# A change to a kernel

A Trainium2 kernel in Tile for eight cores. Each change is traced through the code before it is run; then its result is given, and at the end why.

## The inputs

From the reference program:

~~~python
D_MODEL = 1024
BATCH = 1
SEQ = 1024
DEPTH = 1
RET_HEADS = 4
RET_DK = 128
RET_DV = 256
RET_CHUNK = 128
SWA_HEADS = 8
SWA_KV_HEADS = 2
SWA_DH = 64
WINDOW = 128
D_FF = 4 * D_MODEL
EPS = 1e-6
RET_QK = RET_HEADS * RET_DK
RET_V = RET_HEADS * RET_DV
SWA_Q = SWA_HEADS * SWA_DH
SWA_KV = SWA_KV_HEADS * SWA_DH
IN_SPLITS = (RET_QK, RET_QK, RET_V, RET_V, SWA_Q, SWA_KV, SWA_KV, D_MODEL, D_MODEL)
D_IN = sum(IN_SPLITS)
SPLIT_IDX = tuple(int(i) for i in np.cumsum(IN_SPLITS)[:-1])
MIX_WIDTH = D_MODEL
POOL_WIDTH = MIX_WIDTH // 2
POOL_WINDOWS = (2, 4, 8, 16)
N_POOL_GROUPS = len(POOL_WINDOWS)
POOL_GROUP_WIDTH = POOL_WIDTH // N_POOL_GROUPS
ATTN_WIDTH = MIX_WIDTH - POOL_WIDTH
HEAD_DIM = 64
N_HEADS = ATTN_WIDTH // HEAD_DIM
IN_WIDTH = POOL_WIDTH + 3 * ATTN_WIDTH + N_HEADS
D_FF_2 = 4 * D_MODEL
BLOCK_Q = 128
LN_EPS = 1e-5
NEG_INF = -1e30
ALPHA = float((2.0 * DEPTH) ** 0.25)
BETA = float((8.0 * DEPTH) ** -0.25)
_drawn_inputs = setup_float32
def setup_float32(seed=0):
    out = dict(first_inputs(seed))
    for name, value in second_inputs(seed + 1).items():
        if name != "x":
            out[name + "_2"] = value
    return out
def setup_float32(seed=0):
    import zlib
    import numpy as np
    out = dict(_drawn_inputs(seed))
    spreads = {}
    factors = {'post_mix_norm': 3.557,
     'pre_mlp_norm': 4.133,
     'post_mlp_norm': 4.521,
     'b_f_2': 4.328,
     'pool_scale_2': 3.191,
     'ln2_b_2': 2.667}
    for name, (base, spread) in spreads.items():
        noise = np.random.default_rng([zlib.crc32(name.encode()), seed]).standard_normal(out[name].shape)
        drawn = base * np.exp(spread * noise) if base else spread * noise
        out[name] = __import__('jax').numpy.asarray(drawn.astype(out[name].dtype))
    for name, factor in factors.items():
        out[name] = (out[name] * factor).astype(out[name].dtype)
    return out
def setup_inputs():
    return {k: jnp.asarray(v).astype(jnp.bfloat16) for k, v in setup_float32(0).items()}
~~~

## The kernel

This version passes the check below. Parts that the changes do not touch are left out, as marked.

~~~python
import numpy as np
import ml_dtypes
from concourse import mybir
import concourse.bass as bass
from concourse.libnrt import CoreAddress
from concourse.replica_groups import get_dma_mask_from_physical, logical_to_physical_core_id
BF = mybir.dt.bfloat16
F32 = mybir.dt.float32
AF = mybir.ActivationFunctionType
ALU = mybir.AluOpType
AX = mybir.AxisListType
G8 = [list(range(8))]
EPS = 1e-6
LN_EPS = 1e-5
ALPHA = float(2.0 ** 0.25)
NEG = -1e30
WINS = (2, 4, 8, 16)
def input_shard_spec():
    ax = ("core_a", "core_b", "hbm")
    return {
        "w_up": (None, None, ax),
        "w_down": (None, ax, None),
        "w_mlp1_2": (None, None, ax),
        "w_mlp2_2": (None, ax, None),
        "sinks": (None, ax),
    }
def _tables():
    bf = ml_dtypes.bfloat16
    i = np.arange(128)
    ident = np.eye(128, dtype=np.float32)
    mqk = np.where(i[None, :] > i[:, None], NEG, 0.0).astype(np.float32)
    mkq = np.ascontiguousarray(mqk.T)
    common = np.concatenate([ident, mqk, mkq], axis=1).astype(bf)
    tri = (i[:, None] <= i[None, :]).astype(np.float32)
    ones = np.ones((128, 128), np.float32)
    fcommon = np.concatenate([tri, ones], axis=1)
    percore_f = np.zeros((8, 128, 131), np.float32)
    percore_b = np.zeros((8, 128, 512 + 1024), np.float32)
    k = np.arange(256)
# ... lines 40 to 65 left out
def kernel(tc, ins, outs):
    nc = tc.nc
    out = outs[0]
    common, fcommon, percore_f, percore_b = _tables()
    t_common = nc.inline_tensor(common, name="t_common")
    t_fcommon = nc.inline_tensor(fcommon, name="t_fcommon")
    t_pf = nc.inline_tensor(percore_f.reshape(8 * 128, 131), name="t_pf")
    t_pb = nc.inline_tensor(percore_b.reshape(8 * 128, 1536), name="t_pb")
    V, S, P, T = nc.vector, nc.scalar, nc.gpsimd, nc.tensor
    sp = nc.sync
    with tc.sbuf_pool(name="sb", bufs=1) as sb, tc.psum_pool(name="pa", bufs=2) as pa, tc.psum_pool(name="pb", bufs=4) as pb, tc.manual_schedule(engines={mybir.EngineType.PE, mybir.EngineType.DVE, mybir.EngineType.Activation}):
        def psA(name, shape=(128, 1024), dt=F32):
            return pa.tile(list(shape), dt, tag="A", name=name)
        def psB(name, shape=(128, 512), dt=F32):
            return pb.tile(list(shape), dt, tag="B", name=name)
        def st(name, shape, dt=BF, tag=None):
            return sb.tile(list(shape), dt, name=name, tag=tag or name)
        def dep(later, earlier, sync=True):
            tc.add_manual_dep(later.ins, earlier.ins.name, mybir.DependencyInfo(
                mybir.DependencyClass.Sync if sync else mybir.DependencyClass.NoSync, mybir.DependencyReason.DATA), reason="order")
        def load(dst, src, after=None, eng=None):
            d = (eng or sp).dma_start(out=dst, in_=src)
            if after is not None:
                dep(d, after)
            return d
        def table_set(name):
            S.preload_act_table_set(name)
        def bvec(name, src, n=1024, eng=None, tag=None, after=None):
            t = st("bv_" + name, [128, n], tag=tag)
            load(t[:], src.partition_broadcast(128), after, eng)
            return t
        def rsqrt(o, i, scale, epst):
            S.activation(out=o, in_=i, func=AF.Ln, scale=scale, bias=epst)
            S.activation(out=o, in_=o, func=AF.Exp, scale=-0.5)
        def allgather(name, mine, tag):
            ev = [st(f"{name}{j}", [128, 8] + list(m.shape[1:]), tag=f"{tag}{j}") for j, m in enumerate(mine)]
            with tc.collective(replica_groups=G8, shared_outs=[e[:] for e in ev], sems=len(ev)) as cc:
                for j, (e, m) in enumerate(zip(ev, mine)):
                    n = cc.remote_dma_broadcast_einops(e[:], m[:], remote_sem=cc.sems[j], repeat="R p k t -> S p R k t")
                    cc.wait_inc(cc.sems[j], n, acquire=[e[:]])
            return ev
        def alltoall(name, srcs, dsts):
            with tc.collective(replica_groups=G8, shared_outs=[d[:] for d in dsts], sems=len(dsts)) as cc:
                for j, (s_, d) in enumerate(zip(srcs, dsts)):
                    n = cc.remote_dma_broadcast_einops(d[:], s_[:], remote_sem=cc.sems[j], rearrange="R p S f -> S p R f")
                    cc.wait_inc(cc.sems[j], n, acquire=[d[:]])
        def tpiece(name, j, src, tag, big=False, eng=None):
            p = (psA if big else psB)(f"{name}_ps{j}", (128, 2, 128), BF)
            t = st(f"{name}{j}", [128, 2, 128], tag=f"{tag}{j}")
            for kk in range(2):
                T.transpose(out=p[:, kk, :], in_=src[:, kk * 128:(kk + 1) * 128], identity=ident)
            return t, (V.tensor_copy(out=t[:], in_=p[:]) if eng is V else S.copy(out=t[:], in_=p[:]))
        def tpieces(name, src, n, tag=None):
            return [tpiece(name, j, src[:, j * 256:(j + 1) * 256], tag or name)[0] for j in range(n)]
        wcount = [0]
        def warmup(n):
            wcount[0] += 1
            w_ = psA(f"warm{wcount[0]}")
            for _ in range(n):
                T.matmul(w_[:, 0:512], onesb[:], wrm[:], start=True, stop=True)
        Q4 = [slice(q * 256, (q + 1) * 256) for q in range(4)]
# ... lines 127 to 133 left out
        onesb = st("onesb", [128, 128])
# ... lines 135 to 144 left out
        def xk(k):
            return xT[k // 2][:, k % 2, :]
        def xblk(k, r):
            return xT[k // 2][:, k % 2, r * 128:(r + 1) * 128]
        def wslice(dst, off, n, o, after=None):
            load(dst[:, :, o:o + n], w_in[:, :, bass.ds(off, n)], after)
        def xload(k):
            return sp.dma_start_transpose(out=xr[k // 2][:, k % 2, :], in_=ins["x"][0][:, k * 128:(k + 1) * 128])
        gcol = st("gcol", [128, 8])
        S.dma_start(out=gcol[:], in_=ins["pre_mix_norm"][0].rearrange("(k p) -> p k", p=128))
        cm = st("cm", [128, 384])
        S.dma_start(out=cm[:], in_=t_common[:])
        ident, mqk, mkq = cm[:, 0:128], cm[:, 128:256], cm[:, 256:384]
# ... lines 158 to 169 left out
            m0 = xload(k)
        pf = st("pf", [128, 131], F32)
        pbt = st("pbt", [128, 1536])
        fc = st("fc", [128, 256], F32)
        sinkb = st("sinkb", [128, 1])
        sink = st("sink", [128, 1], F32)
        wslice(wv, pid * 128 + 1024, 128, 0)
# ... lines 177 to 191 left out
        x0 = st("x0", [128, 1024])
# ... lines 193 to 195 left out
        gpost = bvec("gpost", ins["post_mix_norm"][0])
        gpo = bvec("gpo", ins["post_mlp_norm"][0])
        bfv = bvec("bfv", ins["b_f_2"][0], 8)
        load(fc[:], t_fcommon[:])
        gpmc = st("gpmc", [128, 8])
        load(gpmc[:], ins["pre_mlp_norm"][0].rearrange("(k p) -> p k", p=128))
        warmup(12)
        gcf = st("gcf", [128, 8], F32)
        V.tensor_copy(out=gcf[:], in_=gcol[:])
# ... lines 205 to 214 left out
        def prj_mm(k, b):
            for h in range(2):
                o_ = prj[b][:, h * 512:(h + 1) * 512] if b < 2 else prs[h][:]
                T.matmul(o_, wq[:, k, b * 128:(b + 1) * 128], xk(k)[:, h * 512:(h + 1) * 512], start=(k == 0), stop=(k == 7))
        for k, b in [(0, 0), (1, 0), (0, 1), (1, 1), (2, 0), (2, 1), (3, 0), (3, 1), (0, 2), (1, 2), (2, 2), (3, 2)] + [(k, b) for k in range(4, 7) for b in (2, 0, 1)] + [(7, 2), (7, 0)]:
            prj_mm(k, b)
        V.tensor_copy(out=sink[:], in_=sinkb[:])
# ... lines 222 to 231 left out
        qks = st("qks", [128, 1024])
        ksT = st("ksT", [64, 1024])
        qsT = qks[0:64]
        def qks_ev(h):
            hs = slice(h * 512, (h + 1) * 512)
            V.tensor_tensor(out=qks[:, hs], in0=prs[h][:], in1=R0B[:, hs], op=ALU.mult)
            V.tensor_scalar(out=ksT[:, hs], in0=qks[64:128, hs], scalar1=0.125, scalar2=None, op0=ALU.mult)
        qks_ev(0)
        V.tensor_copy(out=kT[:], in_=prj[1][:])
        qks_ev(1)
        vt = st("vt", [128, 8, 128])
# ... lines 243 to 248 left out
        def pv_mm(r2):
            p = psB(f"pv{r2}", (128, 2, 256))
            if r2 == 0:
                for r in range(8):
                    T.matmul(p[:, 0, 192 + r:193 + r], acc[:, r * 128:(r + 1) * 128], onesb[:, 0:1], start=True, stop=True)
            for rr in range(2):
                for k in range(8):
                    T.matmul(p[:, rr, 0:192], xblk(k, 2 * r2 + rr), wv[:, k, :], start=(k == 0), stop=(k == 7))
            return p
        def vt_ev(p, r2):
            V.tensor_tensor(out=vt[:, 2 * r2:2 * r2 + 2, :], in0=p[:, :, 0:128], in1=r0q[:, 2 * r2:2 * r2 + 2].unsqueeze(2).broadcast_to([128, 2, 128]), op=ALU.mult)
        def vst_ev(p, r2):
            for rr in range(2):
                S.activation(out=vst[:, 2 * r2 + rr, 0:64], in_=p[:, rr, 128:192], func=AF.Copy, scale=r0t[:, 2 * r2 + rr:2 * r2 + rr + 1])
        S.copy(out=qT[:], in_=prj[0][:])
        pv0 = pv_mm(0)
        S.activation(out=r0q[:], in_=pv0[:, 0, 192:200], func=AF.Ln, scale=1.0 / 1024, bias=eps6[:])
        S.activation(out=r0t[:], in_=r0q[:], func=AF.Exp, scale=-0.5)
        S.activation(out=r0q[:], in_=r0q[:], func=AF.Exp, scale=-1.0)
# ... lines 268 to 291 left out
        def sw_exp(i2):
            for ii in range(4):
                i = i2 * 4 + ii
                S.activation(out=psw[:, i, :], in_=sw[i2][:, ii, :], func=AF.Exp, bias=nm[:, i:i + 1])
        sw_exp(0)
        ptile = st("ptile", [128, 8, 128])
# ... lines 298 to 303 left out
        kdec = st("kdec", [128, 8, 128])
# ... lines 305 to 307 left out
        S.activation(out=kdec[:], in_=pk[:], func=AF.Copy, scale=pf[:, 128:129])
        sw_exp(1)
        S.activation(out=es[:], in_=nm[:], func=AF.Exp, bias=sink[:])
        ss = st("ss", [128, 1], F32)
        S.activation(out=st("jk0", [128, 1024], tag="junk")[:], in_=x0[:], func=AF.Square, accum_out=ss[:])
# ... lines 313 to 321 left out
        def scan(lo, hi):
            for n in range(lo, hi):
                if n == 0:
                    V.tensor_copy(out=stf[:, 0, :], in_=kv[:, 0, :])
                else:
                    V.scalar_tensor_tensor(out=stf[:, n, :], in0=stf[:, n - 1, :], scalar=pf[:, 130:131], in1=kv[:, n, :], op0=ALU.mult, op1=ALU.add)
        pswT = st("pswT", [128, 8, 2, 128], tag="pt0")
        def sw_t(i4):
            pt = psB(f"pt{i4}", (128, 4, 2, 128), BF)
            for ii in range(4):
                for j in range(2):
                    T.transpose(out=pt[:, ii, j, :], in_=psw[:, i4 * 4 + ii, j * 128:(j + 1) * 128], identity=ident)
            if i4 == 0:
                V.tensor_copy(out=pswT[:, 0:4], in_=pt[:])
            else:
                S.copy(out=pswT[:, 4:8], in_=pt[:])
# ... lines 338 to 340 left out
        V.tensor_copy(out=stb[:], in_=stf[:])
        sw_t(1)
        sg_s = st("sg_s", [128, 8, 128])
        def g_part(r2):
            p = psB(f"pg{r2}", (128, 2, 128))
            for rr in range(2):
                for k in range(8):
                    T.matmul(p[:, rr, :], xblk(k, 2 * r2 + rr), wg[:, k, 0:128], start=(k == 0), stop=(k == 7))
            t = st(f"th{r2}", [128, 2, 128], tag=f"th{r2 % 2}")
            for rr in range(2):
                S.activation(out=t[:, rr, :], in_=p[:, rr, :], func=AF.Tanh, scale=r0h[:, 2 * r2 + rr:2 * r2 + rr + 1])
            V.scalar_tensor_tensor(out=sg_s[:, 2 * r2:2 * r2 + 2, :], in0=t[:], scalar=1.0, in1=p[:], op0=ALU.add, op1=ALU.mult)
# ... lines 353 to 359 left out
        V.tensor_tensor(out=den[:], in0=pvs[:, :, 64], in1=es[:], op=ALU.add)
        V.reciprocal(out=den[:], in_=den[:])
        sw_s = st("sw_s", [128, 8, 64])
        V.tensor_tensor(out=sw_s[:], in0=pvs[:, :, 0:64], in1=den[:].unsqueeze(2).broadcast_to([128, 8, 64]), op=ALU.mult)
# ... lines 364 to 369 left out
        o_s = st("o_s", [128, 8, 128])
        V.tensor_tensor(out=o_s[:], in0=po[:], in1=r0o[:].unsqueeze(2).broadcast_to([128, 8, 128]), op=ALU.mult)
# ... lines 372 to 383 left out
        def gt_part(r2):
            p = psB(f"pgt{r2}", (128, 2, 256))
            for rr in range(2):
                for k in range(8):
                    T.matmul(p[:, rr, :], xblk(k, 2 * r2 + rr), wg[:, k, 128:384], start=(k == 0), stop=(k == 7))
            for rr in range(2):
                S.activation(out=gt_s[:, 2 * r2 + rr, :], in_=p[:, rr, :], func=AF.Tanh, scale=r0h[:, 2 * r2 + rr:2 * r2 + rr + 1])
# ... lines 391 to 397 left out
        V.tensor_scalar(out=rst[:], in0=rst[:], scalar1=r0[:], scalar2=None, op0=ALU.mult)
        table_set("exp_and_others")
        gt_part(1)
        on = st("on", [128, 1024], tag="xrow")
# ... lines 402 to 414 left out
        V.tensor_copy(out=gpmf[:], in_=gpmc[:])
        def rms_bias(name, spt, c=None):
            b_ = st(name + "b", [128, 1], F32)
            V.tensor_tensor(out=b_[:], in0=spt[0][:], in1=spt[1][:], op=ALU.add)
            V.tensor_tensor(out=b_[:], in0=b_[:], in1=spt[2][:], op=ALU.add)
            V.tensor_scalar(out=b_[:], in0=b_[:], scalar1=1.0 / 1024 if c is None else c, scalar2=EPS, op0=ALU.mult, op1=ALU.add)
            return b_
        def rms_factor(name, spt, b_, c=None):
            l_ = st(name + "l", [128, 1], F32)
            S.activation(out=l_[:], in_=spt[3][:], func=AF.Ln, scale=1.0 / 1024 if c is None else c, bias=b_[:])
            return l_
        wup1 = st("wup1", [128, 8, 512])
# ... lines 427 to 431 left out
        wdn1 = st("wdn1", [128, 4, 1024])
# ... lines 433 to 442 left out
        V.tensor_scalar(out=sgf[:, 0:1024], in0=gtf[:, 0:1024], scalar1=0.5, scalar2=0.5, op0=ALU.mult, op1=ALU.add)
# ... lines 444 to 461 left out
        yg = st("yg", [128, 1024], F32, tag="f4")
# ... lines 463 to 471 left out
        S.activation(out=r1[:], in_=r1[:], func=AF.Exp, scale=-0.5)
        x1b = st("x1b", [128, 1024], tag="xrow2")
        warmup(6)
        x1T = []
        for q in range(4):
            V.scalar_tensor_tensor(out=x1b[:, Q4[q]], in0=yg[:, Q4[q]], scalar=r1[:], in1=x0[:, Q4[q]], op0=ALU.mult, op1=ALU.add)
            x1T.append(tpiece("x1T", q, x1b[:, Q4[q]], "mT")[0])
        warmup(6)
        x1 = st("x1", [128, 1024], F32, tag="xres0")
        V.scalar_tensor_tensor(out=x1[:], in0=yg[:], scalar=r1[:], in1=x0[:], op0=ALU.mult, op1=ALU.add)
        def mlp_up(name, xTm_, wup, ubias):
            xg_ = allgather(name + "x", xTm_, "xT")
            uT = st(name + "uT", [128, 4, 1024], tag="uT")
            for h in range(2):
                if h == 0:
                    pu = [psB(f"{name}u{f}")[:] for f in range(4)]
                else:
                    pa2 = [psA(f"{name}u{h}{a}", (128, 2, 512)) for a in range(2)]
                    pu = [pa2[f // 2][:, f % 2, :] for f in range(4)]
                for k in range(8):
                    for f in range(4):
                        mk = T.matmul(pu[f], wup[:, k, f * 128:(f + 1) * 128], xg_[k // 2][:, h * 4:(h + 1) * 4, k % 2, :], start=(k == 0), stop=(k == 7))
                if h == 0:
                    mark = mk
                for f in range(4):
                    rl = st(f"{name}rl{h}{f}", [128, 512], tag=f"rl{f}")
                    if ubias is None:
                        S.activation(out=rl[:], in_=pu[f], func=AF.Relu)
                    else:
                        S.activation(out=rl[:], in_=pu[f], func=AF.Relu, bias=ubias[:, f:f + 1])
                    V.tensor_tensor(out=uT[:, f, h * 512:(h + 1) * 512], in0=rl[:], in1=rl[:], op=ALU.mult)
            return uT, mark
        def mlp_down(name, uT, wdn, each):
            part = [st(f"{name}pt{c}", [128, 8, 256], tag=f"pt{c}") for c in range(4)]
            recv = [st(f"{name}rv{c}", [128, 8, 256], tag=f"xT{c}") for c in range(4)]
            for c in range(4):
                for s2 in range(4):
                    p = psB(f"{name}d{c}{s2}", (128, 2, 256))
                    for s in range(2):
                        so = (s2 * 2 + s) * 128
                        for f in range(4):
                            T.matmul(p[:, s, :], uT[:, f, so:so + 128], wdn[:, f, Q4[c]], start=(f == 0), stop=(f == 3))
                    if s2 % 2 == 0:
                        V.tensor_copy(out=part[c][:, s2 * 2:s2 * 2 + 2, :], in_=p[:])
                    else:
                        S.copy(out=part[c][:, s2 * 2:s2 * 2 + 2, :], in_=p[:])
            alltoall(name + "rs", part, recv)
            for c in range(4):
                v = psB(f"{name}v{c}", (128, 256))
                for r in range(8):
                    T.matmul(v[:], ident, recv[c][:, r, :], start=(r == 0), stop=(r == 7))
                each(c, v[:])
        uT1, mC = mlp_up("ma", x1T, wup1, None)
        w2 = ins["w_in_2"][0].rearrange("(k p) n -> p k n", p=128)
        w2a = st("w2a", [128, 8, 1024], tag="r2a")
        w2b = st("w2b", [128, 8, 520], tag="r2b")
        w2c = st("w2c", [128, 8, 512], tag="r2c")
# ... lines 529 to 543 left out
        S.activation(out=st("jk2", [128, 1024], tag="junk")[:], in_=x1[:], func=AF.Square, accum_out=ss2[:])
        lc2 = st("lc2", [128, 1], F32)
        S.activation(out=lc2[:], in_=ss2[:], func=AF.Ln, scale=1.0 / 1024, bias=eps6[:])
        c4 = st("c4", [128, 1], F32)
        S.activation(out=c4[:], in_=lc2[:], func=AF.Exp, scale=-2.0)
        V.tensor_scalar(out=c4[:], in0=c4[:], scalar1=1.0 / 1024, scalar2=None, op0=ALU.mult)
        V.tensor_scalar(out=lc2[:], in0=lc2[:], scalar1=-1.0, scalar2=None, op0=ALU.mult)
        sp3 = [st(f"sp3{q}", [128, 1], F32) for q in range(4)]
        vg = st("vg", [128, 1024], F32, tag="f4")
        t3 = []
        def each1(c, v):
            S.activation(out=st(f"jk3{c}", [128, 256], tag="junk")[:], in_=v, func=AF.Square, accum_out=sp3[c][:])
            if c == 2:
                t3.append(rms_bias("t3_", sp3, c4[:]))
            if c == 3:
                t3[0] = rms_factor("t3_", sp3, t3[0], c4[:])
            V.tensor_tensor(out=vg[:, Q4[c]], in0=v, in1=gpo[:, Q4[c]], op=ALU.mult)
        mlp_down("ma", uT1, wdn1, each1)
        t3 = t3[0]
        S.activation(out=t3[:], in_=t3[:], func=AF.Exp, scale=-0.5, bias=lc2[:])
        x2b = st("x2b", [128, 1024], tag="xrow")
        warmup(6)
        x2T = []
        for q in range(4):
            V.scalar_tensor_tensor(out=x2b[:, Q4[q]], in0=vg[:, Q4[q]], scalar=t3[:], in1=x1[:, Q4[q]], op0=ALU.mult, op1=ALU.add)
            x2T.append(tpiece("x2T", q, x2b[:, Q4[q]], "rowT")[0])
        lf_s = st("lf_s", [128, 8, 1], F32)
        lf_r = st("lf_r", [128, 8, 1], F32)
        qk_s = st("qk_s", [128, 8, 128], tag="stf")
        qk_r = st("qk_r", [128, 8, 128])
        v_s = st("v_s", [128, 8, 66])
        P.memset(v_s[:, :, 64:66], 1.0)
        va = st("va", [128, 8, 66])
        kTa = st("kTa", [67, 1024], tag="kT")
        qTa = st("qTa", [67, 1024], tag="qT")
        P.memset(qTa[64:67, :], 1.0)
        def x2k(k):
            return x2T[k // 2][:, k % 2, :]
        pfl = psA("pfl", (128, 8))
        pq_ = [psB(f"pq{b}", (128, 8, 64)) for b in range(2)]
        for k in range(8):
            T.matmul(pfl[:], x2k(k), w2b[:, k, 512:520], start=(k == 0), stop=(k == 7))
            for b in range(2):
                T.matmul(pq_[b][:].rearrange("p r f -> p (r f)"), x2k(k), w2a[:, k, b * 512:(b + 1) * 512], start=(k == 0), stop=(k == 7))
        fl = st("fl", [128, 8], F32)
        V.tensor_tensor(out=fl[:], in0=pfl[:], in1=bfv[:], op=ALU.add)
        fa = st("fa", [128, 8], F32)
        S.activation(out=fa[:], in_=fl[:], func=AF.Abs)
        S.activation(out=fa[:], in_=fa[:], func=AF.Exp, scale=-1.0)
        S.activation(out=fa[:], in_=fa[:], func=AF.Ln, bias=1.0)
        V.scalar_tensor_tensor(out=lf_s[:].rearrange("p r o -> p (r o)"), in0=fl[:], scalar=0.0, in1=fa[:], op0=ALU.min, op1=ALU.subtract)
        S.activation(out=qk_s[:, :, 0:64], in_=pq_[0][:], func=AF.Copy, scale=0.125)
        V.tensor_copy(out=qk_s[:, :, 64:128], in_=pq_[1][:])
        pvv = psB("pvv", (128, 8, 64))
        for k in range(8):
            T.matmul(pvv[:].rearrange("p r f -> p (r f)"), x2k(k), w2b[:, k, 0:512], start=(k == 0), stop=(k == 7))
        S.copy(out=v_s[:, :, 0:64], in_=pvv[:])
        alltoall("a2a3", [lf_s, qk_s, v_s], [lf_r, qk_r, va])
        u = st("u", [128, 512])
        pu_ = psB("pu", (128, 512))
        for k in range(8):
            T.matmul(pu_[:], x2k(k), w2c[:, k, :], start=(k == 0), stop=(k == 7))
        x2 = st("x2", [128, 1024], F32, tag="xres1")
        V.scalar_tensor_tensor(out=x2[:], in0=vg[:], scalar=t3[:], in1=x1[:], op0=ALU.mult, op1=ALU.add)
        S.copy(out=u[:], in_=pu_[:])
        halo = st("halo", [128, 512])
        with tc.collective(replica_groups=G8, shared_outs=[halo[:]], sems=1) as cc:
            n = cc.remote_dma_broadcast_einops(halo[:], u[112:128, :], remote_sem=cc.sems[0], repeat="R p f -> S (R p) f")
            cc.wait_inc(cc.sems[0], n, acquire=[halo[:]])
        lfr = lf_r[:].rearrange("p r o -> p (r o)")
        pcf = psA("pcf", (128, 8))
        T.matmul(pcf[:], fc[:, 0:128], lfr, start=True, stop=False)
        for m in range(7):
            T.matmul(pcf[:, m + 1:8], fc[:, 128:256], lfr[:, m:m + 1].broadcast_to([128, 7 - m]), start=False, stop=(m == 6))
        ncf = st("ncf", [128, 8], F32)
        V.tensor_scalar(out=ncf[:], in0=pcf[:], scalar1=-1.0, scalar2=None, op0=ALU.mult)
        ka = st("ka", [128, 8, 3])
        rem = st("rem", [128, 8], F32)
        V.tensor_copy(out=ka[:, :, 0], in_=ncf[:])
        V.tensor_tensor(out=rem[:], in0=ncf[:], in1=ka[:, :, 0], op=ALU.subtract)
        V.tensor_copy(out=ka[:, :, 1], in_=rem[:])
        V.tensor_tensor(out=rem[:], in0=rem[:], in1=ka[:, :, 1], op=ALU.subtract)
        V.tensor_copy(out=ka[:, :, 2], in_=rem[:])
        pka = psA("pka", (128, 8, 128), BF)
        for n in range(8):
            T.transpose(out=pka[64:67, n, :], in_=ka[:, n, :], identity=ident)
        V.tensor_copy(out=kTa[64:67, :], in_=pka[64:67].rearrange("p a b -> p (a b)"))
        ptk = psB("ptk", (128, 8, 128), BF)
        for n in range(8):
            mD = T.transpose(out=ptk[0:64, n, :], in_=qk_r[:, n, 64:128], identity=ident)
        V.tensor_copy(out=kTa[0:64, :], in_=ptk[0:64].rearrange("p a b -> p (a b)"))
        ptq = psB("ptq", (128, 8, 128), BF)
        for n in range(8):
            T.transpose(out=ptq[0:64, n, :], in_=qk_r[:, n, 0:64], identity=ident)
        S.copy(out=qTa[0:64, :], in_=ptq[0:64].rearrange("p a b -> p (a b)"))
        wup2 = st("wup2", [128, 8, 512], tag="wup1")
        wdn2 = st("wdn2", [128, 4, 1024], tag="wdn1")
        gl1 = st("gl1", [128, 8])
        bl1 = st("bl1", [128, 8])
        load(gl1[:], ins["ln1_g_2"][0].rearrange("(k p) -> p k", p=128), mC)
        load(bl1[:], ins["ln1_b_2"][0].rearrange("(k p) -> p k", p=128), mC)
        load(wup2[:], ins["w_mlp1_2"][0].rearrange("(k p) n -> p k n", p=128), mD)
        l1g = bvec("l1g", ins["ln1_g_2"][0], tag="bv_gpre", after=mC)
        l1b = bvec("l1b", ins["ln1_b_2"][0], tag="bv_gpost", after=mC)
        l2g = bvec("l2g", ins["ln2_g_2"][0], tag="bv_gpm", after=mC)
        l2b = bvec("l2b", ins["ln2_b_2"][0], tag="bv_gpo", after=mD)
        gl1f = st("gl1f", [128, 8], F32)
        nmx = st("nmx", [128, 8], F32)
        at_s = st("at_s", [128, 8, 64])
        sp_, pp, tpt, ptt, ov = {}, {}, {}, {}, {}
        def s_pass(i):
            p = psA(f"s{i}")
            sp_[i] = p
            w = (i + 1) * 128
            q_ = qTa[:, i * 128:(i + 1) * 128]
            for c0 in range(0, w, 512):
                c1 = min(c0 + 512, w)
                T.matmul(p[:, c0:c1], q_, kTa[:, c0:c1], start=True, stop=(c1 != w))
                if c1 == w:
                    T.matmul(p[:, i * 128:w], ident, mqk, start=False, stop=True)
        def row_max(i):
            V.tensor_reduce(out=nmx[:, i:i + 1], in_=sp_[i][:, 0:(i + 1) * 128], axis=AX.X, op=ALU.max, negate=True)
        def row_exp(i):
            w = (i + 1) * 128
            pp[i] = st(f"pr{i}", [128, 1024], tag=("vt", "ptile", "kdec")[i % 3])
            S.activation(out=pp[i][:, 0:w], in_=sp_[i][:, 0:w], func=AF.Exp, bias=nmx[:, i:i + 1])
        def row_t(i):
            tpt[i] = psB(f"tp{i}", (128, 8, 128), BF)
            for j in range(i + 1):
                T.transpose(out=tpt[i][:, j, :], in_=pp[i][:, j * 128:(j + 1) * 128], identity=ident)
        def row_ev(i, eng):
            ptt[i] = st(f"ptt{i}", [128, 8, 128], tag=("o_s", "sg_s", "qks")[i % 3])
            (S.copy if eng is S else V.tensor_copy)(out=ptt[i][:, 0:i + 1, :], in_=tpt[i][:, 0:i + 1, :])
        def row_pv(i):
            if i % 2:
                ov[i // 2] = psB(f"ov{i // 2}", (128, 2, 128))
            o_ = ov[i // 2]
            for j in range(i + 1):
                T.matmul(o_[:, i % 2, 0:65], ptt[i][:, j, :], va[:, j, 0:65], start=(j == 0), stop=(j == i))
        def norm(b):
            rec = st(f"rec{b}", [128, 2], F32)
            V.reciprocal(out=rec[:], in_=ov[b][:, :, 64])
            V.tensor_tensor(out=at_s[:, 2 * b:2 * b + 2, :], in0=ov[b][:, :, 0:64], in1=rec[:].unsqueeze(2).broadcast_to([128, 2, 64]), op=ALU.mult)
        s_pass(7); row_max(7); s_pass(6); row_max(6)
        row_exp(7); row_exp(6)
        row_t(7); s_pass(5); row_ev(7, S); row_max(5)
        row_t(6); row_ev(6, V); s_pass(4); row_max(4); row_exp(5); row_exp(4)
        row_pv(7); row_t(5); row_ev(5, V); row_pv(6); norm(3)
        s_pass(3); row_max(3); row_t(4); row_ev(4, S); row_exp(3); row_pv(5)
        s_pass(2); row_max(2); row_t(3); row_ev(3, V); row_exp(2); row_pv(4); norm(2)
        s_pass(1); row_max(1); row_t(2); row_ev(2, V); row_exp(1); row_pv(3)
        s_pass(0); row_max(0); row_t(1); row_ev(1, V); row_exp(0); row_pv(2); norm(1)
        mE = row_t(0); row_ev(0, V); row_pv(1); row_pv(0); norm(0)
        at_r = st("at_r", [128, 8, 64])
        alltoall("a2a4", [at_s], [at_r])
        dT = st("dT", [128, 4, 128])
        pd = psB("pd", (128, 4, 128))
        for g in range(4):
            gs = slice(g * 128, (g + 1) * 128)
            T.matmul(pd[:, g, :], u[:, gs], pbt[:, 512 + g * 128:640 + g * 128], start=True, stop=False)
            T.matmul(pd[:, g, :], halo[:, gs], pbt[:, 1024 + g * 128:1152 + g * 128], start=False, stop=True)
        V.tensor_copy(out=dT[:], in_=pd[:])
        pub = psA("pub", (128, 4))
        for f in range(4):
            for k in range(8):
                mF = T.matmul(pub[:, f:f + 1], wup2[:, k, f * 128:(f + 1) * 128], bl1[:, k:k + 1], start=(k == 0), stop=(k == 7))
        ubias = st("ubias", [128, 4], F32)
        load(wdn2[:], ins["w_mlp2_2"][0].rearrange("(k p) n -> p k n", p=128), mF)
        pp_ = psB("pp", (128, 4, 128))
        plT = st("plT", [128, 4, 128])
        for g in range(4):
            T.matmul(pp_[:, g, :], pw[:, g, :], dT[:, g, :], start=True, stop=True)
        for g in range(4):
            S.activation(out=plT[:, g, :], in_=pp_[:, g, :], func=AF.Copy, scale=pscf[:, g:g + 1])
        S.copy(out=ubias[:], in_=pub[:])
        V.tensor_copy(out=gl1f[:], in_=gl1[:])
        mix = [psB(f"mix{q}", (128, 256)) for q in range(4)]
        def mix_q(q, lo, hi):
            for k in range(lo, hi):
                l = plT[:, k, :] if k < 4 else atT[(k - 4) // 2][:, k % 2, :]
                T.matmul(mix[q][:], l, wo2[:, k, Q4[q]], start=(k == 0), stop=(k == 7))
        for q in range(4):
            mix_q(q, 0, 4)
        for k in range(8):
            V.tensor_scalar(out=wup2[:, k, :], in0=wup2[:, k, :], scalar1=gl1f[:, k:k + 1], scalar2=None, op0=ALU.mult)
        atf = at_r[:].rearrange("p r f -> p (r f)")
        atT = [tpiece("atT", j, atf[:, Q4[j]], "swT", True)[0] for j in range(2)]
        z1 = st("z1", [128, 1024], F32, tag="f4")
# ... lines 732 to 737 left out
        V.bn_aggr(out=mv1[:], in_=bs1[:])
        rs1 = st("rs1", [128, 1], F32)
        rsqrt(rs1[:], mv1[:, 1:2], 1.0, eps5[:])
        warmup(8)
        x3n = st("x3n", [128, 1024], tag="xrow2")
        x3T = []
        for q in range(4):
            V.tensor_scalar(out=x3n[:, Q4[q]], in0=z1[:, Q4[q]], scalar1=mv1[:, 0:1], scalar2=rs1[:], op0=ALU.subtract, op1=ALU.mult)
            x3T.append(tpiece("x3T", q, x3n[:, Q4[q]], "mT")[0])
        warmup(6)
        x3 = st("x3", [128, 1024], F32, tag="xres0")
        V.tensor_scalar(out=z1[:], in0=z1[:], scalar1=mv1[:, 0:1], scalar2=rs1[:], op0=ALU.subtract, op1=ALU.mult)
        V.tensor_tensor(out=x3[:], in0=z1[:], in1=l1g[:], op=ALU.mult)
        V.tensor_tensor(out=x3[:], in0=x3[:], in1=l1b[:], op=ALU.add)
# ... lines 752 to 757 left out
        def each2(c, v):
            V.scalar_tensor_tensor(out=z2[:, Q4[c]], in0=x3[:, Q4[c]], scalar=ALPHA, in1=v, op0=ALU.mult, op1=ALU.add)
            V.bn_stats(out=bs2[:, c, :], in_=z2[:, Q4[c]])
        mlp_down("mb", uT2, wdn2, each2)
        mv2 = st("mv2", [128, 2], F32)
        V.bn_aggr(out=mv2[:], in_=bs2[:])
        rs2 = st("rs2", [128, 1], F32)
        rsqrt(rs2[:], mv2[:, 1:2], 1.0, eps5[:])
        of = st("of", [128, 1024], F32, tag="f4")
        ob = [st(f"ob{h}", [128, 512], tag=("xrow", "xrow2")[h]) for h in range(2)]
        V.scalar_tensor_tensor(out=of[:], in0=z2[:], scalar=mv2[:, 0:1], in1=l2g[:], op0=ALU.subtract, op1=ALU.mult)
# ... lines 769 to 771 left out
        with tc.collective(replica_groups=G8, shared_outs=[o_[:] for o_ in oall], sems=2) as cc:
            for arm in tc.SwitchCoreId([mybir.EngineType.Pool], n=128):
                rank = arm.logical % 8
                base = arm.logical - rank
                def route(src_rank):
                    src = logical_to_physical_core_id(base + src_rank, arm.node_id_4)
                    dst = logical_to_physical_core_id(base, arm.node_id_4)
                    return get_dma_mask_from_physical(src, dst)
# ... lines 780 to 782 left out
                if rank == 0:
                    for h in range(2):
                        cc.wait_inc(cc.sems[h], sum(bin(route(r)).count("1") for r in range(8)), acquire=[oall[h][:]])
        for h in range(2):
            sp.dma_start(out=out[0][:, h * 512:(h + 1) * 512].rearrange("(r p) f -> p r f", p=128), in_=oall[h][:])
~~~

## The check

Each version is built for the chip and then run in the instruction-level simulator with its race detector on. The run must end, and the outputs must be finite and agree with the reference within bounds. A version can fail by a data race, a semaphore race, a deadlock, NaN or inf, wrong values, a read of memory that it has not written, or a refusal by the build. The simulator fills memory that was never written with NaN and refuses most reads of bytes that still belong to an earlier tile. Tile gives a tile its slot at its first write; tiles of one tag take their slots in the order in which the code first writes them, while other ready work may be reordered; a deadlock over slots is found when the kernel is built. The race detector takes semaphore waits and drains, with what follows from them, as order. Queue order serves between TensorE's matmuls and transposes, except in the row-tile case below; on another engine it does not order a compute instruction's write after an earlier compute instruction's read, whatever the distance. It also counts as data races, when nothing orders them, two engines on one PSUM bank and 32-partition quadrant, reads included; two matmuls from different row tiles of one tiling mode into one bank and quadrant; and two Pool instructions in which different Q7 cores both read or both write the same 16 partitions, the cores being counted from each operand's start partition. A wait on an engine's compute instruction covers its earlier compute instructions. Most reads of SBUF or PSUM bytes last written under another tensor's name are refused, padding included.

## Change 1, to the kernel above

~~~diff
--- before.py
+++ after.py
@@ -32,8 +32,7 @@
     mkq = np.ascontiguousarray(mqk.T)
     common = np.concatenate([ident, mqk, mkq], axis=1).astype(bf)
     tri = (i[:, None] <= i[None, :]).astype(np.float32)
-    ones = np.ones((128, 128), np.float32)
-    fcommon = np.concatenate([tri, ones], axis=1)
+    fcommon = tri.astype(bf)
     percore_f = np.zeros((8, 128, 131), np.float32)
     percore_b = np.zeros((8, 128, 512 + 1024), np.float32)
     k = np.arange(256)
@@ -170,7 +169,6 @@
             m0 = xload(k)
         pf = st("pf", [128, 131], F32)
         pbt = st("pbt", [128, 1536])
-        fc = st("fc", [128, 256], F32)
         sinkb = st("sinkb", [128, 1])
         sink = st("sink", [128, 1], F32)
         wslice(wv, pid * 128 + 1024, 128, 0)
@@ -196,7 +194,8 @@
         gpost = bvec("gpost", ins["post_mix_norm"][0])
         gpo = bvec("gpo", ins["post_mlp_norm"][0])
         bfv = bvec("bfv", ins["b_f_2"][0], 8)
-        load(fc[:], t_fcommon[:])
+        trib = st("trib", [128, 128])
+        load(trib[:], t_fcommon[:])
         gpmc = st("gpmc", [128, 8])
         load(gpmc[:], ins["pre_mlp_norm"][0].rearrange("(k p) -> p k", p=128))
         warmup(12)
@@ -478,7 +477,7 @@
             x1T.append(tpiece("x1T", q, x1b[:, Q4[q]], "mT")[0])
         warmup(6)
         x1 = st("x1", [128, 1024], F32, tag="xres0")
-        V.scalar_tensor_tensor(out=x1[:], in0=yg[:], scalar=r1[:], in1=x0[:], op0=ALU.mult, op1=ALU.add)
+        mC = V.scalar_tensor_tensor(out=x1[:], in0=yg[:], scalar=r1[:], in1=x0[:], op0=ALU.mult, op1=ALU.add)
         def mlp_up(name, xTm_, wup, ubias):
             xg_ = allgather(name + "x", xTm_, "xT")
             uT = st(name + "uT", [128, 4, 1024], tag="uT")
@@ -490,9 +489,7 @@
                     pu = [pa2[f // 2][:, f % 2, :] for f in range(4)]
                 for k in range(8):
                     for f in range(4):
-                        mk = T.matmul(pu[f], wup[:, k, f * 128:(f + 1) * 128], xg_[k // 2][:, h * 4:(h + 1) * 4, k % 2, :], start=(k == 0), stop=(k == 7))
-                if h == 0:
-                    mark = mk
+                        mark = T.matmul(pu[f], wup[:, k, f * 128:(f + 1) * 128], xg_[k // 2][:, h * 4:(h + 1) * 4, k % 2, :], start=(k == 0), stop=(k == 7))
                 for f in range(4):
                     rl = st(f"{name}rl{h}{f}", [128, 512], tag=f"rl{f}")
                     if ubias is None:
@@ -501,7 +498,7 @@
                         S.activation(out=rl[:], in_=pu[f], func=AF.Relu, bias=ubias[:, f:f + 1])
                     V.tensor_tensor(out=uT[:, f, h * 512:(h + 1) * 512], in0=rl[:], in1=rl[:], op=ALU.mult)
             return uT, mark
-        def mlp_down(name, uT, wdn, each):
+        def mlp_down(name, uT, wdn, each, mid=None):
             part = [st(f"{name}pt{c}", [128, 8, 256], tag=f"pt{c}") for c in range(4)]
             recv = [st(f"{name}rv{c}", [128, 8, 256], tag=f"xT{c}") for c in range(4)]
             for c in range(4):
@@ -516,12 +513,14 @@
                     else:
                         S.copy(out=part[c][:, s2 * 2:s2 * 2 + 2, :], in_=p[:])
             alltoall(name + "rs", part, recv)
+            if mid is not None:
+                mid()
             for c in range(4):
                 v = psB(f"{name}v{c}", (128, 256))
                 for r in range(8):
                     T.matmul(v[:], ident, recv[c][:, r, :], start=(r == 0), stop=(r == 7))
                 each(c, v[:])
-        uT1, mC = mlp_up("ma", x1T, wup1, None)
+        uT1, mU = mlp_up("ma", x1T, wup1, None)
         w2 = ins["w_in_2"][0].rearrange("(k p) n -> p k n", p=128)
         w2a = st("w2a", [128, 8, 1024], tag="r2a")
         w2b = st("w2b", [128, 8, 520], tag="r2b")
@@ -558,17 +557,27 @@
             if c == 3:
                 t3[0] = rms_factor("t3_", sp3, t3[0], c4[:])
             V.tensor_tensor(out=vg[:, Q4[c]], in0=v, in1=gpo[:, Q4[c]], op=ALU.mult)
-        mlp_down("ma", uT1, wdn1, each1)
+        wup2 = st("wup2", [128, 8, 512], tag="wup1")
+        gl1 = st("gl1", [128, 8])
+        bl1 = st("bl1", [128, 8])
+        load(gl1[:], ins["ln1_g_2"][0].rearrange("(k p) -> p k", p=128), mC)
+        load(bl1[:], ins["ln1_b_2"][0].rearrange("(k p) -> p k", p=128), mC)
+        load(wup2[:], ins["w_mlp1_2"][0].rearrange("(k p) n -> p k n", p=128), mU)
+        ubias = st("ubias", [128, 4], F32)
+        def fold_bias():
+            pub = psA("pub", (128, 4))
+            for f in range(4):
+                for k in range(8):
+                    T.matmul(pub[:, f:f + 1], wup2[:, k, f * 128:(f + 1) * 128], bl1[:, k:k + 1], start=(k == 0), stop=(k == 7))
+            S.copy(out=ubias[:], in_=pub[:])
+        mlp_down("ma", uT1, wdn1, each1, fold_bias)
         t3 = t3[0]
         S.activation(out=t3[:], in_=t3[:], func=AF.Exp, scale=-0.5, bias=lc2[:])
         x2b = st("x2b", [128, 1024], tag="xrow")
         warmup(6)
-        x2T = []
-        for q in range(4):
-            V.scalar_tensor_tensor(out=x2b[:, Q4[q]], in0=vg[:, Q4[q]], scalar=t3[:], in1=x1[:, Q4[q]], op0=ALU.mult, op1=ALU.add)
-            x2T.append(tpiece("x2T", q, x2b[:, Q4[q]], "rowT")[0])
-        lf_s = st("lf_s", [128, 8, 1], F32)
-        lf_r = st("lf_r", [128, 8, 1], F32)
+        lf_s = st("lf_s", [128, 8, 4])
+        lf_r = st("lf_r", [128, 8, 4])
+        V.memset(lf_s[:, :, 3:4], 0.0)
         qk_s = st("qk_s", [128, 8, 128], tag="stf")
         qk_r = st("qk_r", [128, 8, 128])
         v_s = st("v_s", [128, 8, 66])
@@ -577,21 +586,39 @@
         kTa = st("kTa", [67, 1024], tag="kT")
         qTa = st("qTa", [67, 1024], tag="qT")
         P.memset(qTa[64:67, :], 1.0)
+        x2T = []
         def x2k(k):
             return x2T[k // 2][:, k % 2, :]
-        pfl = psA("pfl", (128, 8))
+        def x2_piece(q):
+            V.scalar_tensor_tensor(out=x2b[:, Q4[q]], in0=vg[:, Q4[q]], scalar=t3[:], in1=x1[:, Q4[q]], op0=ALU.mult, op1=ALU.add)
+            x2T.append(tpiece("x2T", q, x2b[:, Q4[q]], "rowT", True)[0])
         pq_ = [psB(f"pq{b}", (128, 8, 64)) for b in range(2)]
-        for k in range(8):
+        pfl = psB("pfl", (128, 8))
+        def qk_mm(k):
             T.matmul(pfl[:], x2k(k), w2b[:, k, 512:520], start=(k == 0), stop=(k == 7))
             for b in range(2):
                 T.matmul(pq_[b][:].rearrange("p r f -> p (r f)"), x2k(k), w2a[:, k, b * 512:(b + 1) * 512], start=(k == 0), stop=(k == 7))
+        x2_piece(0)
+        x2_piece(1)
+        qk_mm(0); qk_mm(1)
+        x2_piece(2)
+        qk_mm(2); qk_mm(3)
+        x2_piece(3)
+        for k in range(4, 8):
+            qk_mm(k)
         fl = st("fl", [128, 8], F32)
         V.tensor_tensor(out=fl[:], in0=pfl[:], in1=bfv[:], op=ALU.add)
         fa = st("fa", [128, 8], F32)
         S.activation(out=fa[:], in_=fl[:], func=AF.Abs)
         S.activation(out=fa[:], in_=fa[:], func=AF.Exp, scale=-1.0)
         S.activation(out=fa[:], in_=fa[:], func=AF.Ln, bias=1.0)
-        V.scalar_tensor_tensor(out=lf_s[:].rearrange("p r o -> p (r o)"), in0=fl[:], scalar=0.0, in1=fa[:], op0=ALU.min, op1=ALU.subtract)
+        V.scalar_tensor_tensor(out=fl[:], in0=fl[:], scalar=0.0, in1=fa[:], op0=ALU.min, op1=ALU.subtract)
+        def split3(dst, src, rem):
+            V.tensor_copy(out=dst[:, :, 0], in_=src)
+            V.tensor_tensor(out=rem, in0=src, in1=dst[:, :, 0], op=ALU.subtract)
+            V.tensor_copy(out=dst[:, :, 1], in_=rem)
+            V.tensor_tensor(out=dst[:, :, 2], in0=rem, in1=dst[:, :, 1], op=ALU.subtract)
+        split3(lf_s, fl[:], fa[:])
         S.activation(out=qk_s[:, :, 0:64], in_=pq_[0][:], func=AF.Copy, scale=0.125)
         V.tensor_copy(out=qk_s[:, :, 64:128], in_=pq_[1][:])
         pvv = psB("pvv", (128, 8, 64))
@@ -599,54 +626,39 @@
             T.matmul(pvv[:].rearrange("p r f -> p (r f)"), x2k(k), w2b[:, k, 0:512], start=(k == 0), stop=(k == 7))
         S.copy(out=v_s[:, :, 0:64], in_=pvv[:])
         alltoall("a2a3", [lf_s, qk_s, v_s], [lf_r, qk_r, va])
-        u = st("u", [128, 512])
         pu_ = psB("pu", (128, 512))
-        for k in range(8):
-            T.matmul(pu_[:], x2k(k), w2c[:, k, :], start=(k == 0), stop=(k == 7))
-        x2 = st("x2", [128, 1024], F32, tag="xres1")
-        V.scalar_tensor_tensor(out=x2[:], in0=vg[:], scalar=t3[:], in1=x1[:], op0=ALU.mult, op1=ALU.add)
-        S.copy(out=u[:], in_=pu_[:])
-        halo = st("halo", [128, 512])
-        with tc.collective(replica_groups=G8, shared_outs=[halo[:]], sems=1) as cc:
-            n = cc.remote_dma_broadcast_einops(halo[:], u[112:128, :], remote_sem=cc.sems[0], repeat="R p f -> S (R p) f")
-            cc.wait_inc(cc.sems[0], n, acquire=[halo[:]])
-        lfr = lf_r[:].rearrange("p r o -> p (r o)")
-        pcf = psA("pcf", (128, 8))
-        T.matmul(pcf[:], fc[:, 0:128], lfr, start=True, stop=False)
+        def u_mm(lo, hi):
+            for k in range(lo, hi):
+                T.matmul(pu_[:], x2k(k), w2c[:, k, :], start=(k == 0), stop=(k == 7))
+        u_mm(0, 3)
+        pcf = psA("pcf", (128, 8, 4))
+        T.matmul(pcf[:], trib[:], lf_r[:], start=True, stop=False)
         for m in range(7):
-            T.matmul(pcf[:, m + 1:8], fc[:, 128:256], lfr[:, m:m + 1].broadcast_to([128, 7 - m]), start=False, stop=(m == 6))
+            T.matmul(pcf[:, m + 1:8, :], onesb[:], lf_r[:, m:m + 1, :].broadcast_to([128, 7 - m, 4]), start=False, stop=(m == 6))
         ncf = st("ncf", [128, 8], F32)
-        V.tensor_scalar(out=ncf[:], in0=pcf[:], scalar1=-1.0, scalar2=None, op0=ALU.mult)
+        V.tensor_reduce(out=ncf[:], in_=pcf[:], axis=AX.X, op=ALU.add, negate=True)
         ka = st("ka", [128, 8, 3])
         rem = st("rem", [128, 8], F32)
-        V.tensor_copy(out=ka[:, :, 0], in_=ncf[:])
-        V.tensor_tensor(out=rem[:], in0=ncf[:], in1=ka[:, :, 0], op=ALU.subtract)
-        V.tensor_copy(out=ka[:, :, 1], in_=rem[:])
-        V.tensor_tensor(out=rem[:], in0=rem[:], in1=ka[:, :, 1], op=ALU.subtract)
-        V.tensor_copy(out=ka[:, :, 2], in_=rem[:])
-        pka = psA("pka", (128, 8, 128), BF)
-        for n in range(8):
-            T.transpose(out=pka[64:67, n, :], in_=ka[:, n, :], identity=ident)
-        V.tensor_copy(out=kTa[64:67, :], in_=pka[64:67].rearrange("p a b -> p (a b)"))
-        ptk = psB("ptk", (128, 8, 128), BF)
-        for n in range(8):
-            mD = T.transpose(out=ptk[0:64, n, :], in_=qk_r[:, n, 64:128], identity=ident)
-        V.tensor_copy(out=kTa[0:64, :], in_=ptk[0:64].rearrange("p a b -> p (a b)"))
+        split3(ka, ncf[:], rem[:])
         ptq = psB("ptq", (128, 8, 128), BF)
         for n in range(8):
             T.transpose(out=ptq[0:64, n, :], in_=qk_r[:, n, 0:64], identity=ident)
         S.copy(out=qTa[0:64, :], in_=ptq[0:64].rearrange("p a b -> p (a b)"))
-        wup2 = st("wup2", [128, 8, 512], tag="wup1")
+        ptk = psB("ptk", (128, 8, 128), BF)
+        for n in range(8):
+            mD = T.transpose(out=ptk[0:64, n, :], in_=qk_r[:, n, 64:128], identity=ident)
+        pka = psA("pka", (128, 8, 128), BF)
+        for n in range(8):
+            T.transpose(out=pka[64:67, n, :], in_=ka[:, n, :], identity=ident)
+        V.tensor_copy(out=kTa[0:64, :], in_=ptk[0:64].rearrange("p a b -> p (a b)"))
+        V.tensor_copy(out=kTa[64:67, :], in_=pka[64:67].rearrange("p a b -> p (a b)"))
         wdn2 = st("wdn2", [128, 4, 1024], tag="wdn1")
-        gl1 = st("gl1", [128, 8])
-        bl1 = st("bl1", [128, 8])
-        load(gl1[:], ins["ln1_g_2"][0].rearrange("(k p) -> p k", p=128), mC)
-        load(bl1[:], ins["ln1_b_2"][0].rearrange("(k p) -> p k", p=128), mC)
-        load(wup2[:], ins["w_mlp1_2"][0].rearrange("(k p) n -> p k n", p=128), mD)
+        load(wdn2[:], ins["w_mlp2_2"][0].rearrange("(k p) n -> p k n", p=128), mD)
         l1g = bvec("l1g", ins["ln1_g_2"][0], tag="bv_gpre", after=mC)
         l1b = bvec("l1b", ins["ln1_b_2"][0], tag="bv_gpost", after=mC)
         l2g = bvec("l2g", ins["ln2_g_2"][0], tag="bv_gpm", after=mC)
         l2b = bvec("l2b", ins["ln2_b_2"][0], tag="bv_gpo", after=mD)
+        u_mm(3, 5)
         gl1f = st("gl1f", [128, 8], F32)
         nmx = st("nmx", [128, 8], F32)
         at_s = st("at_s", [128, 8, 64])
@@ -684,39 +696,46 @@
             rec = st(f"rec{b}", [128, 2], F32)
             V.reciprocal(out=rec[:], in_=ov[b][:, :, 64])
             V.tensor_tensor(out=at_s[:, 2 * b:2 * b + 2, :], in0=ov[b][:, :, 0:64], in1=rec[:].unsqueeze(2).broadcast_to([128, 2, 64]), op=ALU.mult)
-        s_pass(7); row_max(7); s_pass(6); row_max(6)
-        row_exp(7); row_exp(6)
-        row_t(7); s_pass(5); row_ev(7, S); row_max(5)
-        row_t(6); row_ev(6, V); s_pass(4); row_max(4); row_exp(5); row_exp(4)
-        row_pv(7); row_t(5); row_ev(5, V); row_pv(6); norm(3)
-        s_pass(3); row_max(3); row_t(4); row_ev(4, S); row_exp(3); row_pv(5)
-        s_pass(2); row_max(2); row_t(3); row_ev(3, V); row_exp(2); row_pv(4); norm(2)
-        s_pass(1); row_max(1); row_t(2); row_ev(2, V); row_exp(1); row_pv(3)
-        s_pass(0); row_max(0); row_t(1); row_ev(1, V); row_exp(0); row_pv(2); norm(1)
-        mE = row_t(0); row_ev(0, V); row_pv(1); row_pv(0); norm(0)
-        at_r = st("at_r", [128, 8, 64])
-        alltoall("a2a4", [at_s], [at_r])
+        u = st("u", [128, 512])
+        halo = st("halo", [128, 512])
         dT = st("dT", [128, 4, 128])
+        plT = st("plT", [128, 4, 128])
+        x2 = st("x2", [128, 1024], F32, tag="xres1")
+        s_pass(7); row_max(7); s_pass(6); row_max(6); s_pass(3); row_max(3)
+        u_mm(5, 8)
+        row_exp(7); row_exp(6); row_exp(3)
+        S.copy(out=u[:], in_=pu_[:])
+        with tc.collective(replica_groups=G8, shared_outs=[halo[:]], sems=1) as cc:
+            n = cc.remote_dma_broadcast_einops(halo[:], u[112:128, :], remote_sem=cc.sems[0], repeat="R p f -> S (R p) f")
+            cc.wait_inc(cc.sems[0], n, acquire=[halo[:]])
+        row_t(7); row_ev(7, V); s_pass(5); row_max(5); s_pass(4); row_max(4)
+        row_t(3); row_ev(3, S); row_t(6); row_ev(6, V)
+        row_pv(7); s_pass(2); row_max(2); row_exp(5); row_exp(4); row_exp(2)
+        row_pv(6); norm(3)
+        row_t(5); row_ev(5, V); row_t(2); row_ev(2, S); row_t(4); row_ev(4, S)
+        s_pass(1); row_max(1); s_pass(0); row_max(0); row_exp(1); row_exp(0)
+        row_pv(3); row_pv(2); norm(1)
+        row_pv(5); row_pv(4); norm(2)
+        row_t(1); row_ev(1, V)
         pd = psB("pd", (128, 4, 128))
         for g in range(4):
             gs = slice(g * 128, (g + 1) * 128)
             T.matmul(pd[:, g, :], u[:, gs], pbt[:, 512 + g * 128:640 + g * 128], start=True, stop=False)
             T.matmul(pd[:, g, :], halo[:, gs], pbt[:, 1024 + g * 128:1152 + g * 128], start=False, stop=True)
-        V.tensor_copy(out=dT[:], in_=pd[:])
-        pub = psA("pub", (128, 4))
-        for f in range(4):
-            for k in range(8):
-                mF = T.matmul(pub[:, f:f + 1], wup2[:, k, f * 128:(f + 1) * 128], bl1[:, k:k + 1], start=(k == 0), stop=(k == 7))
-        ubias = st("ubias", [128, 4], F32)
-        load(wdn2[:], ins["w_mlp2_2"][0].rearrange("(k p) n -> p k n", p=128), mF)
+        row_t(0); row_ev(0, V)
+        S.copy(out=dT[:], in_=pd[:])
+        row_pv(1); row_pv(0); norm(0)
+        at_r = st("at_r", [128, 8, 64])
+        alltoall("a2a4", [at_s], [at_r])
         pp_ = psB("pp", (128, 4, 128))
-        plT = st("plT", [128, 4, 128])
         for g in range(4):
             T.matmul(pp_[:, g, :], pw[:, g, :], dT[:, g, :], start=True, stop=True)
         for g in range(4):
             S.activation(out=plT[:, g, :], in_=pp_[:, g, :], func=AF.Copy, scale=pscf[:, g:g + 1])
-        S.copy(out=ubias[:], in_=pub[:])
+        V.scalar_tensor_tensor(out=x2[:], in0=vg[:], scalar=t3[:], in1=x1[:], op0=ALU.mult, op1=ALU.add)
         V.tensor_copy(out=gl1f[:], in_=gl1[:])
+        for k in range(8):
+            V.tensor_scalar(out=wup2[:, k, :], in0=wup2[:, k, :], scalar1=gl1f[:, k:k + 1], scalar2=None, op0=ALU.mult)
         mix = [psB(f"mix{q}", (128, 256)) for q in range(4)]
         def mix_q(q, lo, hi):
             for k in range(lo, hi):
@@ -724,8 +743,6 @@
                 T.matmul(mix[q][:], l, wo2[:, k, Q4[q]], start=(k == 0), stop=(k == 7))
         for q in range(4):
             mix_q(q, 0, 4)
-        for k in range(8):
-            V.tensor_scalar(out=wup2[:, k, :], in0=wup2[:, k, :], scalar1=gl1f[:, k:k + 1], scalar2=None, op0=ALU.mult)
         atf = at_r[:].rearrange("p r f -> p (r f)")
         atT = [tpiece("atT", j, atf[:, Q4[j]], "swT", True)[0] for j in range(2)]
         z1 = st("z1", [128, 1024], F32, tag="f4")
@@ -738,12 +755,13 @@
         V.bn_aggr(out=mv1[:], in_=bs1[:])
         rs1 = st("rs1", [128, 1], F32)
         rsqrt(rs1[:], mv1[:, 1:2], 1.0, eps5[:])
-        warmup(8)
+        warmup(14)
         x3n = st("x3n", [128, 1024], tag="xrow2")
         x3T = []
         for q in range(4):
             V.tensor_scalar(out=x3n[:, Q4[q]], in0=z1[:, Q4[q]], scalar1=mv1[:, 0:1], scalar2=rs1[:], op0=ALU.subtract, op1=ALU.mult)
             x3T.append(tpiece("x3T", q, x3n[:, Q4[q]], "mT")[0])
+            warmup(1)
         warmup(6)
         x3 = st("x3", [128, 1024], F32, tag="xres0")
         V.tensor_scalar(out=z1[:], in0=z1[:], scalar1=mv1[:, 0:1], scalar2=rs1[:], op0=ALU.subtract, op1=ALU.mult)
~~~

### Trace

1. Hunks in the diff's order.
- `_tables`: `fcommon` shrinks from [128, 256] fp32 to a bf16 `tri` [128, 128].
- `fc` is removed; `trib` [128, 128] bf16 is added and loaded.
- `mC` becomes the DVE instruction that writes `x1`. `mark` is now the last up-projection matmul (h = 1).
- `mlp_down` gains `mid`, called after its alltoall. `wup2`, `gl1`, `bl1`, `ubias` and their loads move up, and `fold_bias` uses a tag A tile `pub`.
- `lf_s`/`lf_r` become bf16 [128, 8, 4], with column 3 set to zero. The `x2T` pieces use tag A, `pfl` moves to tag B, and projection matmuls interleave with the pieces.
- `split3` is added. `u_mm` is cut into 0–3, 3–5 and 5–8, and `pcf` becomes [128, 8, 4].
- `ptq`, `ptk`, `pka` are reordered; the `wdn2` load moves to after `mD`.
- The attention rows are rescheduled: 7, 6, 3 first, then 5, 4, 2, 1, 0. The halo collective moves inside. `s{i}` uses tag A, `tp{i}` and `ov` tag B, `pr{i}` tags vt/ptile/kdec, `ptt{i}` tags o_s/sg_s/qks.
- `x2` and the `wup2` scaling move; the warmups grow.

2. Table change. Does bf16 lose anything in `tri`? Its entries are 0 and 1, both exact. `onesb` is [128, 128] and replaces the ones half. `trib` is written by `load(trib[:], t_fcommon[:])` long before `pcf`, and the shapes agree.

3. Early `wup2`. Its slot is tag `wup1` with `bufs=1`. The last readers of `wup1` are the `mlp_up` matmuls of h = 1, the final one being `mark`, returned as `mU`, on which the load depends. `fold_bias` runs before the scaling by `gl1f`, so it sees unscaled weights, as before. `bl1` is loaded after `mC`. `pub` is [128, 4] in a tag A slot and is released by `S.copy(out=ubias[:], in_=pub[:])`. Each column is a closed group of 8 matmuls before the next one starts.

4. Log-gate parts. `split3(lf_s, fl[:], fa[:])` writes columns 0 to 2 and the memset writes column 3, so the whole of `lf_s` is written before it is sent. `fa` is read as `in1` before it is reused as `rem`. For `pcf`, the first matmul covers all 32 columns with start; for m = 0 blocks 1 to 7, of four columns each, accumulate, for m = 6 only block 7. Operands are bf16 on both sides. `tensor_reduce` sums four fp32 values into fp32 `ncf`, taking one PSUM input, and `negate` reproduces the former multiplication by -1.

5. Tag B before the rows. `pfl`, `pq0`, `pq1` and `pvv` take the four slots; `pu` follows once `fl` has read `pfl`. `ptq` and `ptk` follow once the `qk_s` evacuations have read the `pq` tiles. All of those reads come earlier in code than the waiters on their own engines. `pu` stays open over `u_mm(0, 3)`, `u_mm(3, 5)`, `u_mm(5, 8)`, with start only at k = 0 and its own bank, so no other group clears its bits.

6. Tag A at the first rows. There are two slots. `s7` and `s6` take them; `s3` is the third. Can `s_pass(3)` ever get a slot, given that `row_exp(7)` is written after it? `row_exp(7)` is on ScalarE and needs only `s7` and `nmx` from `row_max(7)`, which precedes `row_max(3)` on VectorE. So `row_exp(7)` runs, `s7` is freed, and `s3` enters. This does not cycle.

7. The `pr` tags. The unchanged line is `pp[i] = st(f"pr{i}", [128, 1024], tag=("vt", "ptile", "kdec")[i % 3])`, in a pool with `bufs=1`. For i = 7, 7 % 3 = 1: ptile. For i = 6, 0: vt. For i = 3, 0: vt again. The new order is `row_exp(7); row_exp(6); row_exp(3)`. What frees `pr6` so that `pr3` can be first written? The only reader of `pr6` is `row_t(6)`, whose transposes take `pp[6]`.

8. Where `row_t(6)` stands. The PE order after `u_mm(5, 8)` is `row_t(7)`, `s_pass(5)`, `s_pass(4)`, `row_t(3)`, `row_t(6)`. `manual_schedule` names PE, DVE and Activation, so these queues keep code order. `row_t(3)` reads `pp[3]`, written by `row_exp(3)`; `row_exp(3)` waits for vt, held by `pr6`; `pr6` is released only after `row_t(6)`, which stands behind `row_t(3)` on PE. That is a closed cycle: `row_t(3)` → `row_exp(3)` → release of `pr6` → `row_t(6)` → `row_t(3)`.

9. Is there an escape if PE work could be reordered? `row_t` first writes `tp{i}` of tag B, and tiles of one tag are first written in code order, so `tp3` must precede `tp6`. The cycle survives.

10. An earlier block on the same chain. `s5` takes the second freed A slot (`s7`'s or `s6`'s). `s_pass(4)` then needs the slot of `s3` or `s5`. `s3` goes with `row_exp(3)`, already stuck; `s5` goes with `row_exp(5)`, which stands behind `row_exp(3)` on ScalarE. So PE already stops at `s_pass(4)`. The copy of `u` on ScalarE, after `row_exp(3)`, stops too, and with it the halo send.

11. The `ptt` tags. ("o_s", "sg_s", "qks")[i % 3] gives o_s for both 3 and 6. `row_ev(3, S)` is written before `row_ev(6, V)`, so `ptt6` waits for `row_pv(3)`, the last reader of `ptt3`. On PE `row_pv(6)`, which needs `ptt6`, comes before `row_pv(3)`. This is a second, independent cycle.

12. Did the former order avoid this? There rows ran 7, 6, 5, 4, 3, and `row_t(6)` and `row_pv(6)` came before `row_exp(3)` and `row_ev(3, V)`. The reuse distance of three rows matched `% 3`; the new order, placing row 3 beside row 6, breaks it.

13. Remaining places. `wdn2` replaces `wdn1` after `mD`, which follows the first block's down projection. `x2` now reads `vg`, `t3`, `x1` later, while `z1`, which shares tag f4 with `vg`, is first written after it. No certain fault shows there. Part of `_tables` is left out, but nothing in this verdict rests on it.

14. Weighing. The slot cycles in steps 8 and 11 hold on every schedule and follow from printed lines alone. A deadlock over slots is found when the kernel is built, before any value is compared. No illegal operand was found ahead of it. The forecast is a deadlock over the vt slot between `pr6` and `pr3`, with o_s as a second one.

Verdict before the run: it deadlocks (chance of passing: 3 in 100).

### Result

The version deadlocked.

~~~text
concourse.bass_interp.DeadlockException: Deadlock detected!
Tile pr3_1557 (needed by I-1558, InstActivation from kernel.py::681) is waiting for a slot of tag 'vt' of pool 'sb' (bufs=1); all of that tag's slots are held by pr6_1555.
Tile s4_1580 (needed by I-1581, InstMatmult from kernel.py::673) is waiting for a slot of tag 'A' of pool 'pa' (bufs=2); all of that tag's slots are held by s3_1546, s5_1575.
If the tiles on a line above must be live at the same time, raise bufs= for their tag or give some of them another tag.
Core 0, ins I-1559, InstTensorCopy from kernel.py::707 deadlocked waiting for instruction I-1558, InstActivation from kernel.py::681 to start in instruction I-1559
Core 0, ins I-1562, InstRemoteDMABroadcastHostgenTriggerAnt from kernel.py::709 deadlocked waiting for instruction I-1559, InstTensorCopy from kernel.py::707 to complete in instruction I-1562
Core 0, ins I-1563, InstRemoteWaitInc from kernel.py::710 deadlocked waiting for instruction I-1562, InstRemoteDMABroadcastHostgenTriggerAnt from kernel.py::709 to complete in instruction I-1563
Core 0, ins I-1582, InstMatmult from kernel.py::673 deadlocked waiting for instruction I-1581, InstMatmult from kernel.py::673 to start in instruction I-1582
Core 0, ins I-1583, InstMatmult from kernel.py::675 deadlocked waiting for instruction I-1582, InstMatmult from kernel.py::673 to start in instruction I-1583
Core 0, ins I-1583, InstMatmult from kernel.py::675 deadlocked waiting for instruction I-1581, InstMatmult from kernel.py::673 to start in instruction I-1583
Core 0, ins I-1584, InstTensorReduce from kernel.py::677 deadlocked waiting for instruction I-1581, InstMatmult from kernel.py::673 to complete in instruction I-1584
Core 0, ins I-1584, InstTensorReduce from kernel.py::677 deadlocked waiting for instruction I-1583, InstMatmult from kernel.py::675 to complete in instruction I-1584
[cut]
~~~

## Trying a fix

Step 8 found this: pr3_1557 needs tag vt, held by pr6_1555, so line 681 stalls; s4_1580, behind s3_1546 and s5_1575, is step 10's consequence. Step 11's o_s cycle is the same slip. Both tag choices must follow the new row order, without undoing that order.

~~~diff
--- before.py
+++ after.py
@@ -678,5 +678,5 @@
         def row_exp(i):
             w = (i + 1) * 128
-            pp[i] = st(f"pr{i}", [128, 1024], tag=("vt", "ptile", "kdec")[i % 3])
+            pp[i] = st(f"pr{i}", [128, 1024], tag=("vt", "ptile", "kdec", "kdec", "vt", "ptile", "vt", "ptile")[i])
             S.activation(out=pp[i][:, 0:w], in_=sp_[i][:, 0:w], func=AF.Exp, bias=nmx[:, i:i + 1])
         def row_t(i):
@@ -685,5 +685,5 @@
                 T.transpose(out=tpt[i][:, j, :], in_=pp[i][:, j * 128:(j + 1) * 128], identity=ident)
         def row_ev(i, eng):
-            ptt[i] = st(f"ptt{i}", [128, 8, 128], tag=("o_s", "sg_s", "qks")[i % 3])
+            ptt[i] = st(f"ptt{i}", [128, 8, 128], tag=("sg_s", "o_s", "o_s", "qks", "qks", "sg_s", "o_s", "sg_s")[i])
             (S.copy if eng is S else V.tensor_copy)(out=ptt[i][:, 0:i + 1, :], in_=tpt[i][:, 0:i + 1, :])
         def row_pv(i):
~~~

Rows 7, 6 and 3 now hold three different slots in each family. Every later pr tile follows its predecessor's transposes. Only ptt4 waits, for row_pv(3), which needs nothing behind row_ev(4, S). Two A and four B slots suffice on recount, and no space is added. The remaining risk is a race or wrong value in the gate split, early wup2 or moved halo, which the deadlock would have hidden; a pass is likely. Chance of passing: 82 in 100.

The patched version passed the check.

The run confirms that nothing else stopped the build and that the values agree; the patched version was not run on a chip. The patch cures the fault for the check and keeps the new row order. "Only ptt4 waits" is false: `ptt5`, `ptt2`, `ptt1` and `ptt0` wait for `row_pv(7)`, `row_pv(6)`, `row_pv(2)` and `row_pv(5)`. Only `ptt4` waits for a product written after its evacuation, and that wait also holds `row_exp(1)` behind it on ScalarE. No run tested the `ptt` hunk alone.

## Why change 1 failed

The deciding rule is that a tile takes its slot at its first write, as the check states, and keeps it until its last use, read or write, has finished; the message names `pr6` as the holder of vt. With `bufs=1`, neither that last use nor anything it waits for may stand behind an instruction that writes or needs the new tile on a queue kept in code order by `manual_schedule`. Before the change, descending rows kept two tiles of one tag three rows apart, which put each last reader first.

On a chip. The build stops while the instructions are being ordered, so no program exists and nothing reaches a chip.

The trace in hindsight. The forecast was right. Steps 7 and 8 decided it, and step 10 foresaw the message's second line and the halted halo send. Step 11's second cycle recounts correctly, but the message does not show it and no run tested it alone; the patched version lacks it. Its pass also bears out the values in step 4, whose lines the patch leaves alone. The steps that carry the verdict, 7 to 11, rest on printed lines; the fill of `onesb`, which step 2 takes as ones, is not printed.

To carry over. When the processing order of loop items changes, recompute every rotating slot tag in the new order, and check that neither the previous holder's last use nor anything it waits for stands behind the new tile's first write or that write's dependents on an in-order queue.
